# A change to a kernel

A Trainium2 kernel in Tile for eight cores. Each change is traced through the code before it is run; then its result is given, and at the end why.

## The inputs

From the reference program:

~~~python
D_MODEL = 2048
BATCH = 1
SEQ = 256
DEPTH = 2
N_MIXERS = 2
N_A = (DEPTH + N_MIXERS - 1) // N_MIXERS
N_B = DEPTH // N_MIXERS
EPS = 1e-6
ROPE_THETA = 10000.0
A_HEADS = 16
A_HEAD_DIM = D_MODEL // A_HEADS
A_Q_WIDTH = A_HEADS * A_HEAD_DIM
IDX_HEADS = 16
IDX_DIM = 64
TOPK_MAX = 256
Q_BLOCK = 128
A_OFF_K = A_Q_WIDTH
A_OFF_V = A_OFF_K + A_HEAD_DIM
A_OFF_QI = A_OFF_V + A_HEAD_DIM
A_OFF_KI = A_OFF_QI + IDX_HEADS * IDX_DIM
A_OFF_WI = A_OFF_KI + IDX_DIM
A_IN = A_OFF_WI + IDX_HEADS
B_HEADS = 8
B_V_DIM = D_MODEL // B_HEADS
B_QK_DIM = B_V_DIM // 2
CHUNK = 64
B_OFF_K = B_HEADS * B_QK_DIM
B_OFF_V = 2 * B_HEADS * B_QK_DIM
B_OFF_O = B_OFF_V + B_HEADS * B_V_DIM
B_OFF_G = B_OFF_O + B_HEADS * B_V_DIM
B_IN = B_OFF_G + 2 * B_HEADS
M_INIT = -1e30
D_FF = 5632
CONV_WIDTH = 3
kernel_name = "hybrid_dsa_mlstm_convffn"
_drawn_inputs = setup_float32
def setup_float32(seed: int = 0) -> dict:
    key = jax.random.key(0)
    ks = jax.random.split(key, 20)
    def nrm(k, shape, scale):
        return jax.random.normal(k, shape, jnp.float32) * scale
    x = nrm(ks[0], (BATCH, SEQ, D_MODEL), 1.0)
    a_norm = 1.0 + nrm(ks[1], (N_A, D_MODEL), 0.02)
    a_w_in = nrm(ks[2], (N_A, D_MODEL, A_IN), D_MODEL ** -0.5)
    a_q_gain = 1.0 + nrm(ks[3], (N_A, A_HEAD_DIM), 0.02)
    a_k_gain = 1.0 + nrm(ks[4], (N_A, A_HEAD_DIM), 0.02)
    a_idx_k_gain = 1.0 + nrm(ks[5], (N_A, IDX_DIM), 0.02)
    a_w_out = nrm(ks[6], (N_A, A_Q_WIDTH, D_MODEL), A_Q_WIDTH ** -0.5)
    b_norm = 1.0 + nrm(ks[7], (N_B, D_MODEL), 0.02)
    b_w_in = nrm(ks[8], (N_B, D_MODEL, B_IN), D_MODEL ** -0.5)
    b_gate_bias = jnp.concatenate([nrm(ks[9], (N_B, B_HEADS), 0.1),
                                   3.0 + nrm(ks[10], (N_B, B_HEADS), 0.1)], axis=-1)
    b_head_norm = 1.0 + nrm(ks[11], (N_B, B_HEADS * B_V_DIM), 0.02)
    b_w_out = nrm(ks[12], (N_B, B_HEADS * B_V_DIM, D_MODEL), (B_HEADS * B_V_DIM) ** -0.5)
    f_norm = 1.0 + nrm(ks[13], (DEPTH, D_MODEL), 0.02)
    f_w_up = nrm(ks[14], (DEPTH, D_MODEL, 2 * D_FF), D_MODEL ** -0.5)
    f_conv_w = nrm(ks[15], (DEPTH, CONV_WIDTH, D_FF), CONV_WIDTH ** -0.5)
    f_conv_b = nrm(ks[16], (DEPTH, D_FF), 0.02)
    f_w_down = nrm(ks[17], (DEPTH, D_FF, D_MODEL), D_FF ** -0.5)
    return {"x": x, "a_norm": a_norm, "a_w_in": a_w_in, "a_q_gain": a_q_gain,
            "a_k_gain": a_k_gain, "a_idx_k_gain": a_idx_k_gain, "a_w_out": a_w_out,
            "b_norm": b_norm, "b_w_in": b_w_in, "b_gate_bias": b_gate_bias,
            "b_head_norm": b_head_norm, "b_w_out": b_w_out,
            "f_norm": f_norm, "f_w_up": f_w_up, "f_conv_w": f_conv_w,
            "f_conv_b": f_conv_b, "f_w_down": f_w_down}
def setup_float32(seed=0):
    import zlib
    import numpy as np
    out = dict(_drawn_inputs(seed))
    spreads = {}
    factors = {'a_q_gain': 8.0, 'a_k_gain': 8.0, 'b_norm': 2.98, 'b_head_norm': 6.492, 'f_conv_b': 3.277}
    for name, (base, spread) in spreads.items():
        noise = np.random.default_rng([zlib.crc32(name.encode()), seed]).standard_normal(out[name].shape)
        drawn = base * np.exp(spread * noise) if base else spread * noise
        out[name] = __import__('jax').numpy.asarray(drawn.astype(out[name].dtype))
    for name, factor in factors.items():
        out[name] = (out[name] * factor).astype(out[name].dtype)
    return out
def setup_inputs():
    return {k: jnp.asarray(v).astype(jnp.bfloat16) for k, v in setup_float32(0).items()}
~~~

## The kernel

This version passes the check below. Parts that the changes do not touch are left out, as marked.

~~~python
import contextlib
import ml_dtypes
import numpy as np
import concourse.bass as bass
import concourse.tile as tile
from concourse import mybir
BF = mybir.dt.bfloat16
F32 = mybir.dt.float32
F16 = mybir.dt.float16
I32 = mybir.dt.int32
A = mybir.AluOpType
AF = mybir.ActivationFunctionType
AX = mybir.AxisListType
C8 = ("core_a", "core_b", "hbm")
NEG = -1.0e30
REPL = -3.0e38
EPS = 1e-6
NSEM = 48
def input_shard_spec():
    return {
        "f_conv_w": (None, None, C8),
        "f_conv_b": (None, C8),
        "f_norm": (None, C8),
        "b_norm": (None, C8),
        "b_head_norm": (None, C8),
        "f_w_down": (None, C8, None),
        "a_w_out": (None, None, C8),
        "b_w_out": (None, None, C8),
    }
def _rope(dim):
    inv = (1.0 / (np.float32(10000.0) ** (np.arange(0, dim, 2, dtype=np.float32) / np.float32(dim)))).astype(np.float32)
    ang = np.arange(256, dtype=np.float32)[:, None] * inv[None, :]
    c, s = np.cos(ang).astype(np.float32), np.sin(ang).astype(np.float32)
    cc = np.concatenate([c, c], 1)
    ss = np.concatenate([-s, s], 1)
    both = np.stack([cc, ss])
    return both.reshape(2, 2, 128, dim).transpose(2, 0, 1, 3).reshape(128, -1)
# ... lines 38 to 55 left out
def _core_consts():
    p = np.arange(128)
    a = p % 16
    out = np.zeros((8, 128, 4), np.float32)
    for c in range(8):
        out[c, :, 0] = (a // 8) * 64 + 8 * c + a % 8
        out[c, :, 1] = 16 * c + a
        out[c, :, 2] = p - 8 * c
        out[c, :, 3] = p - 16 * c
    return out.reshape(8 * 128, 4)
def kernel(tc, ins, outs):
    with contextlib.ExitStack() as es:
        _kernel(tc, ins, outs, es)
def _kernel(tc, ins, outs, es):
    nc = tc.nc
    V, S, G, T = nc.vector, nc.scalar, nc.gpsimd, nc.tensor
# ... lines 72 to 77 left out
    K = es.enter_context(tc.sbuf_pool(name="konst", bufs=1))
    W = es.enter_context(tc.sbuf_pool(name="wts", bufs=1))
    X = es.enter_context(tc.sbuf_pool(name="exch", bufs=1))
    Y = es.enter_context(tc.sbuf_pool(name="act", bufs=2))
    Y1 = es.enter_context(tc.sbuf_pool(name="act1", bufs=1))
    pa_cm = tc.sbuf_pool(name="phase_a", bufs=1)
    YA = pa_cm.__enter__()
    PP = es.enter_context(tc.psum_pool(name="pp", bufs=1))
    NB = {"mm": 3, "sm": 3, "ap": 2}
    def psum(shape, dt, name, tag):
        return PP.tile(shape, dt, name=name, tag=tag, bufs=NB[tag])
    es.enter_context(tc.manual_schedule())
    SEG0 = [(0, 64), (64, 64), (128, 128)]
    SEG1 = [(0, 128), (128, 128)]
    q_rx = [X.tile([128, 2, 8, 16], F16, name=f"q_rx{b}") for b in (0, 1)]
    i_rx = [X.tile([128, 8, 16], F32, name=f"i_rx{b}") for b in (0, 1)]
    kv_rx = [X.tile([128, 8, 32], F32, name=f"kv_rx{b}") for b in (0, 1)]
    kw_rx = [X.tile([128, 8, 10], F32, name=f"kw_rx{b}") for b in (0, 1)]
    o_rx = [X.tile([128, 8, 16, n // 8], BF, name=f"o_rx{s}") for s, (_, n) in enumerate(SEG0)]
    m0 = X.tile([128, 8, 2, 128], BF, name="m_rx0")
    hA = [X.tile([128, 8, 2, n], BF, name=f"hA{s}") for s, (_, n) in enumerate(SEG0)]
    hB = [X.tile([128, 8, 2, 128], BF, name=f"hB{b}") for b in (0, 1)]
    hC0 = X.tile([128, 8, 2, 128], BF, name="hC0")
    sA = [X.tile([8, n], F32, name=f"sA{s}") for s, (_, n) in enumerate(SEG0)]
    sB = [X.tile([8, 128], F32, name=f"sB{b}") for b in (0, 1)]
    sC = [X.tile([8, 128], F32, name=f"sC{b}") for b in (0, 1)]
    rA = [[X.tile([128, 8, n], BF, name=f"rA{s}{t}") for t in (0, 1)] for s, (_, n) in enumerate(SEG0)]
    rC0 = [X.tile([128, 8, 128], BF, name=f"rC0{t}") for t in (0, 1)]
# ... lines 106 to 109 left out
    r_rx = [rA, [rC0, rA[2]]]
    hist = []
    def wload(o, i, depth=3):
        ins_ = nc.sync.dma_start(out=o, in_=i)
        if len(hist) >= depth:
            tc.add_manual_dep(
                ins_.ins, hist[-depth].ins.name,
                mybir.DependencyInfo(mybir.DependencyClass.Sync, mybir.DependencyReason.DATA),
                reason="dma queue depth",
            )
        hist.append(ins_)
        return ins_
    x = ins["x"]
    xv = x[0, :, :].rearrange("(b p) f -> p b f", p=128)
    xt = [YA.tile([128, 2048], BF, name="xt0"), W.tile([128, 2048], BF, name="xt1", tag="dn0")]
    rows = YA.tile([24, 128], BF, name="rows")
    cb = K.tile([128, cnp.shape[1]], BF, name="cb")
# ... lines 127 to 134 left out
    aws = [W.tile([128, 4, 426], BF, name=f"w_in{c}", tag=f"dn{c + 1}") for c in range(4)]
# ... lines 136 to 140 left out
    gq = YA.tile([128, 128], BF, name="gq")
    nc.sync.dma_start(out=gq[:], in_=ins["a_q_gain"][0, :].partition_broadcast(128))
    gk = YA.tile([128, 128], BF, name="gk")
    nc.sync.dma_start(out=gk[:], in_=ins["a_k_gain"][0, :].partition_broadcast(128))
    rope_a = YA.tile([128, 2, 2, 128], F32, name="rope_a")
# ... lines 146 to 150 left out
    ccore = K.tile([128, 4], F32, name="ccore")
    nc.sync.dma_start(out=ccore[:], in_=cc_dram[bass.ds(pid * 128, 128), :])
    rope_i = K.tile([128, 2, 2, 64], F32, name="rope_i")
    nc.sync.dma_start(out=rope_i[:].rearrange("p a b c -> p (a b c)"), in_=ri_dram[:, :])
    nc.sync.dma_start(out=cb[:, 128:], in_=c_dram[:, 128:])
    gi = YA.tile([128, 64], BF, name="gi")
# ... lines 157 to 159 left out
    xs = YA.tile([128, 2, 256], BF, name="xs")
    wload(xs[:], xv[:, :, bass.ds(pid * 256, 256)])
    crow = YA.tile([8, 704], BF, name="crow")
    wload(crow[0:6, :], ins["f_conv_w"][:, :, :].rearrange("l t c -> (l t) c"))
    wload(crow[6:8, :], ins["f_conv_b"][:, :])
    hg = YA.tile([128, 256], BF, name="hg")
    wload(hg[:], ins["b_head_norm"][0, :].partition_broadcast(128))
    gbias = YA.tile([128, 16], BF, name="gbias")
    wload(gbias[:], ins["b_gate_bias"][0, :].partition_broadcast(128))
    wo_a = W.tile([128, 16, 256], BF, name="w_o", tag="w_o")
    def load_wo(w, src):
        for k0 in (0, 4, 8, 12):
            wload(w[:, k0 : k0 + 4, :], src[0, k0 * 128 : (k0 + 4) * 128, :].rearrange("(k p) c -> p k c", p=128))
    up_w = {}
    dn_w = {}
    UP_W = (640, 512, 256)
    def load_up(l, rest=None):
        src = ins["f_w_up"][l, :, :].rearrange("(k p) c -> p k c", p=128)
        if not rest:
            up_w[l] = [W.tile([128, 16, w], BF, name=f"up{l}_{c}", tag=f"up{c}") for c, w in enumerate(UP_W)]
        t0, t1, t2 = up_w[l]
        if not rest:
            for k in range(0, 16, 2):
                wload(t0[:, k : k + 2, :], src[:, k : k + 2, bass.ds(pid * 704 + 64, 640)])
        if rest is False:
            return
        for k in range(0, 16, 2):
            if k % 8 == 0:
                wload(t1[:, k : k + 8, 0:64], src[:, k : k + 8, bass.ds(pid * 704, 64)])
            wload(t1[:, k : k + 2, 64:512], src[:, k : k + 2, bass.ds(pid * 704 + 5632, 448)])
        for k in range(0, 16, 4):
            wload(t2[:, k : k + 4, :], src[:, k : k + 4, bass.ds(pid * 704 + 5632 + 448, 256)])
    def up_lhs(l, j, k):
        c, o = (0, j) if j < 5 else (1, j - 5) if j < 9 else (2, j - 9)
        return up_w[l][c][:, k, o * 128 : (o + 1) * 128]
    def load_dn(l):
        dn_w[l] = []
        for c in range(6):
            t = W.tile([128, 2048], BF, name=f"dn{l}_{c}", tag=f"dn{c}")
            n = 128 if c < 5 else 64
            r0 = 64 + c * 128 if c < 5 else 0
            if c == 5:
                G.memset(t[64:128, :], 0.0)
            for h in (0, 1024):
                wload(t[0:n, h : h + 1024], ins["f_w_down"][l, r0 : r0 + n, h : h + 1024])
            dn_w[l].append(t)
    idb, _, _, _, iota, q0c, q1c, _ = [cb[:, a:b] for a, b in coff]
    warm = K.tile([128, 512], BF, name="warm")
    V.memset(warm[:], 0.0)
    eps = K.tile([128, 1], F32, name="eps")
    V.memset(eps[:], EPS)
    def heat(n, w=512):
        ps = psum([128, 512], F32, "heat", "sm")
        for _ in range(n):
            T.matmul(ps[:, 0:w], warm[:, 0:128], warm[:, 0:w], start=True, stop=True)
    NLE, GEL = "natural_log_exp_and_others", "gelu_and_others"
    cur_table = [None]
    def table(name):
        if cur_table[0] != name:
            S.preload_act_table_set(name)
            cur_table[0] = name
    table(NLE)
    heat(8)
    idh = K.tile([128, 128], F16, name="idh")
    V.tensor_copy(idh[:], idb)
    onef = K.tile([128, 128], F32, name="onef")
    V.memset(onef[:], 1.0)
    oneb = K.tile([128, 1], BF, name="oneb")
# ... lines 228 to 230 left out
    gains = K.tile([128, 24], F32, name="gains")
    V.tensor_copy(gains[:, 0:22], gps[:, 0:22])
    def f32_of(i, name):
        a, b = coff[i]
        t = K.tile([128, b - a], F32, name=name)
        G.tensor_copy(t[:], cb[:, a:b])
        return t[:]
    ident = f32_of(0, "identf")
    def tables(gain, name, blocks, pool=None):
        d = gain.shape[1]
        rp = rope_a if d == 128 else rope_i
        gf = YA.tile([128, d], F32, name=f"gf_{name}")
        G.tensor_copy(gf[:], gain)
        ta = YA.tile([128, 2, d], F32, name=f"ta_{name}")
        tb = YA.tile([128, 2, d], F32, name=f"tb_{name}")
# ... lines 246 to 251 left out
    tq = tables(gq[:], "q", (0, 1))
    tk = tables(gk[:], "k", (0, 1))
    cmask = [YA.tile([128, 128], F32, name=f"cmask{b}") for b in (0, 1)]
    tsel = [YA.tile([128, 128], F32, name=f"tsel{b}") for b in (0, 1)]
    cst = {}
    def mid_consts():
        for b in (0, 1):
            V.tensor_scalar(cmask[b][:], iota, ccore[:, b : b + 1], NEG, A.is_gt, A.mult)
            V.tensor_scalar(tsel[b][:], (q0c, q1c)[b], ccore[:, 2 + b : 3 + b], None, A.is_equal)
        cst["ti"] = tables(gi[:], "i", (0, 1))
        cst["sel"] = f32_of(3, "self")
        cst["hm"] = f32_of(7, "hmf")
    def late_consts():
        cst["triu"] = f32_of(1, "triuf")
        cst["cneg"] = f32_of(2, "cnegf")
        tps = psum([128, 6, 8], BF, "tps", "sm")
        for i in range(6):
            n, o = (128, 64 + i * 128) if i < 5 else (64, 0)
            T.transpose(tps[0:n, i, :], crow[0:8, o : o + n], idb[0:8, 0:8])
        V.tensor_copy(taps[:, 0:5, :], tps[:, 0:5, :])
        V.tensor_copy(taps[0:64, 5, :], tps[0:64, 5, :])
        G.tensor_copy(hgf[:], hg[:])
        for j in (0, 1):
            G.tensor_copy(gb2[:, j : j + 1], gbias[:, bass.ds(pidp + 8 * j, 1)])
    taps = K.tile([128, 6, 8], F32, name="taps")
    V.memset(taps[:], 0.0)
    hgf = K.tile([128, 256], F32, name="hgf")
    gb2 = K.tile([128, 2], F32, name="gb2")
    def rsq(dst, src, scale):
        n = src.shape[0]
        table(NLE)
        S.activation(dst, src, AF.Ln, scale=scale, bias=eps[0:n, :])
        S.activation(dst, dst, AF.Exp, scale=-0.5)
    hT = Y1.tile([128, 2, 256], F32, name="hT")
    coll = es.enter_context(tc.collective(replica_groups=[list(range(8))], shared_outs=shared, sems=NSEM))
    sem_i = [0]
    def exchange(dst, src, kind, pat):
        s = coll.sems[sem_i[0]]
        sem_i[0] += 1
        inc = coll.remote_dma_broadcast_einops(dst, src, remote_sem=s, **{kind: pat})
        coll.wait_inc(s, inc, acquire=[dst])
    class Lane:
        def __init__(self, gen, t):
            self.gen, self.t, self.done = gen, t, False
    clock = [0.0]
    lanes = []
    def spawn(gen, delay=0):
        l = Lane(gen, clock[0] + delay)
        lanes.append(l)
        return l
    def step(l):
        try:
            r = next(l.gen)
        except StopIteration:
            l.done = True
            lanes.remove(l)
            return
        l.t = max(l.t, clock[0]) + r
    def pump(until, skip=None):
        while True:
            c = [l for l in lanes if l.t <= until and not l.gen.gi_running]
            if not c:
                break
            l = min(c, key=lambda l: l.t)
            clock[0] = max(clock[0], l.t)
            step(l)
        clock[0] = max(clock[0], until)
    def join(l):
        while not l.done:
            c = [q for q in lanes if not q.gen.gi_running]
            q = min(c, key=lambda q: q.t)
            clock[0] = max(clock[0], q.t)
            step(q)
    def main(gen):
        for dt in gen:
            pump(clock[0] + dt)
    xsq = W.tile([128, 2048], BF, name="xsq", tag="up1")
    xhl1 = W.tile([128, 16, 256], BF, name="xhl1", tag="up2")
    xhi0 = YA.tile([128, 16, 128], F16, name="xhi0")
    xlo0 = W.tile([128, 16, 128], BF, name="xlo0", tag="dn5")
    xhi = lambda b, k: xhl1[:, k, 0:128].bitcast(F16) if b else xhi0[:, k, :]
    xlo = lambda b, k: xhl1[:, k, 128:256] if b else xlo0[:, k, :]
    rs_x = YA.tile([128, 2], F32, name="rs_x")
    def x_prep(b):
        for g in range(4):
            ps = psum([128, 4, 128], BF, "xps", "mm")
            for j in range(4):
                k = 4 * g + j
                T.transpose(ps[:, j, :], xt[b][:, k * 128 : (k + 1) * 128], idb)
            for j in range(4):
                k = 4 * g + j
                S.activation(xhi(b, k), ps[:, j, :], AF.Copy, scale=gains[:, k : k + 1])
                V.scalar_tensor_tensor(xlo(b, k), ps[:, j, :], gains[:, k : k + 1], xhi(b, k), A.mult, A.subtract)
            yield 1050
        xss = YA.tile([128, 2], F32, name=f"xss{b}")
        for h in (0, 1):
            hs = slice(h * 1024, (h + 1) * 1024)
            S.activation(xsq[:, hs], xt[b][:, hs], AF.Square, accum_out=xss[:, h : h + 1])
            yield 200
        sm = YA.tile([128, 1], F32, name=f"xsm{b}")
        V.tensor_tensor(sm[:], xss[:, 0:1], xss[:, 1:2], A.add)
        rsq(rs_x[:, b : b + 1], sm[:], 1.0 / 2048)
    def in_proj_q(b):
        ps = psum([128, 288], F32, "apq", "ap")
        for k in range(16):
            T.matmul(ps[:], xhi(b, k), aws[k // 4][:, k % 4, 0:288], start=(k == 0), stop=(k == 15))
        return ps
    def in_proj_i(b):
        ps = psum([128, 138], F32, "api", "ap")
        for k in range(16):
            w = aws[k // 4][:, k % 4, 288:426]
            T.matmul(ps[:], xhi(b, k), w, start=(k == 0), stop=False)
            T.matmul(ps[:], xlo(b, k), w, start=False, stop=(k == 15))
        return ps
    ow = lambda b, t: t.rearrange("p (f s a) -> p s f a", f=2, s=8) if b == 0 else t.rearrange("p (s f a) -> p s f a", f=2, s=8)
    ov = lambda t: t.rearrange("p s (f a) -> p s f a", f=2)
    def post_q(b, ps):
        rs = rs_x[:, b : b + 1]
        kvs = YA.tile([128, 32], F32, name="kvs")
        S.activation(kvs[:], ps[:, 256:288], AF.Copy, scale=rs)
        exchange(kv_rx[b][:], kvs[:], "repeat", "R p f -> S p R f")
        sq = YA.tile([128, 2, 128], BF, name="qsq")
        qss = YA.tile([128, 2], F32, name="qss")
        for h in (0, 1):
            S.activation(sq[:, h, :], ps[:, h * 128 : (h + 1) * 128], AF.Square, scale=rs, accum_out=qss[:, h : h + 1])
        f = YA.tile([128, 2], F32, name="qf")
        rsq(f[:], qss[:], 1.0 / 128)
        qv = ps[:, 0:256].rearrange("p (h d) -> p h d", h=2)
        bc = lambda t, sl, n: t[:, b, sl].unsqueeze(1).to_broadcast([128, 2, n])
        t1 = YA.tile([128, 2, 128], F32, name="qt1")
        t2 = YA.tile([128, 2, 128], F32, name="qt2")
        qr = YA.tile([128, 2, 128], F16, name="qr")
        lo, hi = slice(0, 64), slice(64, 128)
        V.scalar_tensor_tensor(t1[:], qv, rs, bc(tq[0], slice(0, 128), 128), A.mult, A.mult)
        V.scalar_tensor_tensor(t2[:, :, lo], qv[:, :, hi], rs, bc(tq[1], lo, 64), A.mult, A.mult)
        V.scalar_tensor_tensor(t2[:, :, hi], qv[:, :, lo], rs, bc(tq[1], hi, 64), A.mult, A.mult)
        V.tensor_tensor(t1[:], t1[:], t2[:], A.add)
        yield 1400
        V.tensor_tensor(qr[:], t1[:], f[:].unsqueeze(2).to_broadcast([128, 2, 128]), A.mult)
        yield 400
        tx = YA.tile([128, 8, 2, 16], F16, name="qtx")
        tp = psum([128, 2, 128], F16, "qtp", "sm")
        for h in (0, 1):
            T.transpose(tp[:, h, :], qr[:, h, :], idh[:])
        V.tensor_copy(ov(tx[:, :, 0, :]), ow(b, tp[:, 0, :]))
        S.activation(ov(tx[:, :, 1, :]), ow(b, tp[:, 1, :]), AF.Copy)
        exchange(q_rx[b][:], tx[:], "rearrange", "R p S g a -> S p g R a")
    def post_i(b, ps):
        rs = rs_x[:, b : b + 1]
        kws = YA.tile([128, 10], F32, name="kws")
        S.activation(kws[:], ps[:, 128:138], AF.Copy, scale=rs)
        exchange(kw_rx[b][:], kws[:], "repeat", "R p f -> S p R f")
        tii = YA.tile([128, 8, 16], F32, name="qti")
        i1 = YA.tile([128, 2, 64], F32, name="it1")
        i2 = YA.tile([128, 2, 64], F32, name="it2")
        pv = ps[:, 0:128].rearrange("p (h d) -> p h d", h=2)
        ri = lambda c, sl, n: rope_i[:, c, b, sl].unsqueeze(1).to_broadcast([128, 2, n])
        l, h = slice(0, 32), slice(32, 64)
        V.scalar_tensor_tensor(i1[:], pv, rs, ri(0, slice(0, 64), 64), A.mult, A.mult)
        V.scalar_tensor_tensor(i2[:, :, l], pv[:, :, h], rs, ri(1, l, 32), A.mult, A.mult)
        V.scalar_tensor_tensor(i2[:, :, h], pv[:, :, l], rs, ri(1, h, 32), A.mult, A.mult)
        V.tensor_tensor(i1[:], i1[:], i2[:], A.add)
        yield 1000
        ip = psum([128, 128], F32, "itp", "sm")
        T.transpose(ip[:], i1[:].rearrange("p h d -> p (h d)"), ident)
        V.tensor_copy(ov(tii[:]), ow(b, ip[:]))
        exchange(i_rx[b][:], tii[:], "rearrange", "R p S a -> S p R a")
    kT = YA.tile([128, 256], F16, name="kT")
    kiT = YA.tile([128, 256], F32, name="kiT")
    v_s = YA.tile([128, 2, 128], BF, name="v_s")
    wi_s = YA.tile([128, 2, 16], F32, name="wi_s")
    def keys(b):
        rx = kv_rx[b]
        ss = YA.tile([128, 1], F32, name="kss")
        t0 = YA.tile([128, 4, 32], BF, name="kt0")
        S.activation(t0[:], rx[:, 0:4, :], AF.Square, accum_out=ss[:])
        f = YA.tile([128, 1], F32, name="kf")
        rsq(f[:], ss[:], 1.0 / 128)
        t1 = YA.tile([128, 4, 32], F32, name="kt1")
        t2 = YA.tile([128, 4, 32], F32, name="kt2")
        ko = YA.tile([128, 128], F16, name="ko")
        rr = lambda t: t.rearrange("p (r c) -> p r c", c=32)
        V.tensor_tensor(t1[:], rx[:, 0:4, :], rr(tk[0][:, b, :]), A.mult)
        V.tensor_tensor(t2[:, 0:2, :], rx[:, 2:4, :], rr(tk[1][:, b, 0:64]), A.mult)
        V.tensor_tensor(t2[:, 2:4, :], rx[:, 0:2, :], rr(tk[1][:, b, 64:128]), A.mult)
        V.tensor_tensor(t1[:], t1[:], t2[:], A.add)
        yield 900
        V.tensor_scalar(ko[:], t1[:].rearrange("p r c -> p (r c)"), f[:], None, A.mult)
        S.activation(v_s[:, b, :].rearrange("p (r c) -> p r c", r=4), rx[:, 4:8, :], AF.Copy)
        yield 300
        kp = psum([128, 128], F16, "kkp", "sm")
        T.transpose(kp[:], ko[:], idh[:])
        S.activation(kT[:, b * 128 : (b + 1) * 128], kp[:], AF.Copy)
        yield 400
    def keys_i(b):
        rx = kw_rx[b]
        kw = YA.tile([128, 80], F32, name="kw")
        V.tensor_copy(kw[:].rearrange("p (r c) -> p r c", r=8), rx[:])
        V.tensor_scalar(wi_s[:, b, :], kw[:, 64:80], 1.0 / 32, None, A.mult)
        yield 200
        ss = YA.tile([128, 1], F32, name="kiss")
        t00 = YA.tile([128, 64], BF, name="kt00")
        S.activation(t00[:], kw[:, 0:64], AF.Square, accum_out=ss[:])
        f = YA.tile([128, 1], F32, name="kif")
        rsq(f[:], ss[:], 1.0 / 64)
        ki = YA.tile([128, 2, 64], F32, name="ki")
        u1 = YA.tile([128, 64], F32, name="ku1")
        u2 = YA.tile([128, 64], F32, name="ku2")
        ti = cst["ti"]
        V.tensor_tensor(u1[:], kw[:, 0:64], ti[0][:, b, :], A.mult)
        V.tensor_tensor(u2[:, 0:32], kw[:, 32:64], ti[1][:, b, 0:32], A.mult)
        V.tensor_tensor(u2[:, 32:64], kw[:, 0:32], ti[1][:, b, 32:64], A.mult)
        V.tensor_tensor(u1[:], u1[:], u2[:], A.add)
        yield 800
        V.tensor_scalar(ki[:], u1[:].unsqueeze(1).to_broadcast([128, 2, 64]), f[:], None, A.mult)
        yield 300
        ip = psum([128, 128], F32, "kip", "sm")
        T.transpose(ip[:], ki[:].rearrange("p h d -> p (h d)"), ident)
        V.tensor_copy(kiT[:, b * 128 : (b + 1) * 128], ip[:])
        yield 500
    def logits(b):
        nk = 128 * (b + 1)
        lp = psum([128, 2, 256], F32, "lgp", "sm")
        for g in (0, 1):
            T.matmul(lp[:, g, 0:nk], q_rx[b][:, g, :, :].rearrange("p r a -> p (r a)"), kT[:, 0:nk], start=True, stop=True)
        lg = YA.tile([128, 2, 256], F32, name="lg")
        if b:
            S.activation(lg[:, :, 0:128], lp[:, :, 0:128], AF.Copy)
        d0 = nk - 128
        V.tensor_tensor(lg[:, :, d0:nk], lp[:, :, d0:nk], cmask[b][:].unsqueeze(1).to_broadcast([128, 2, 128]), A.add)
        return lg
    def softmax_pv(b, lg, s, half):
        nk = 128 * (b + 1)
        c = 128.0 ** -0.5
        mx = YA.tile([128, 2], F32, name="smx")
        V.tensor_reduce(mx[:], lg[:, :, 0:nk], AX.X, A.max)
        yield 400 * (b + 1)
        V.tensor_scalar(mx[:], mx[:], -c, None, A.mult)
        pe = YA.tile([128, 2, 256], F32, name="pe")
        sm = YA.tile([128, 2], F32, name="ssm")
        for g in (0, 1):
            table(NLE)
            table(NLE)
            S.activation(pe[:, g, 0:nk], lg[:, g, 0:nk], AF.Exp, scale=c, bias=mx[:, g : g + 1], accum_out=sm[:, g : g + 1])
        yield 800 + 250 * b
        V.reciprocal(sm[:], sm[:])
        yield 200
        pn = YA.tile([128, 2, 256], BF, name="pn")
        V.tensor_tensor(pn[:, :, 0:nk], pe[:, :, 0:nk], sm[:].unsqueeze(2).to_broadcast([128, 2, nk]), A.mult)
        yield 400 * (b + 1)
        tp = psum([128, 2, 2, 128], BF, "ptp", "sm")
        pt = YA.tile([128, 2, 2, 128], BF, name="pt")
        for j in range(b + 1):
            for g in (0, 1):
                T.transpose(tp[:, j, g, :], pn[:, g, j * 128 : (j + 1) * 128], idb)
        V.tensor_copy(pt[:, 0 : b + 1, :, :], tp[:, 0 : b + 1, :, :])
        yield 600
        op = psum([128, 2, 128], F32, "avp", "sm")
        for j in range(b + 1):
            T.matmul(op[:], v_s[:, j, :], pt[:, j, :, :], start=(j == 0), stop=(j == b))
        n = SEG0[s][1] // 8
        osb = YA.tile([128, 8, 2, n], BF, name=f"osb{s}")
        src = op[:].rearrange("p g (r a) -> p r g a", r=8)
        V.tensor_copy(osb[:], src if half is None else src[:, :, :, half * 8 : half * 8 + 8])
        exchange(o_rx[s][:], osb[:].rearrange("p r g a -> p (r g) a"), "repeat", "R p h a -> S p R h a")
        yield 500
    def topk(b, out_):
        nk = 128 * (b + 1)
        wp = psum([128, 16], F32, "wps", "sm")
        T.matmul(wp[:], tsel[b][:], wi_s[:, b, :], start=True, stop=True)
        wq = YA.tile([128, 2], F32, name="wq")
        wt = YA.tile([128, 16], F32, name="wt")
        for g in (0, 1):
            V.tensor_tensor_reduce(wt[:], wp[:], cst["hm"][:, g * 16 : (g + 1) * 16], 1.0, 0.0, A.mult, A.add, wq[:, g : g + 1])
        yield 300
        rel = YA.tile([128, 2, 256], F32, name="rel")
        for g in (0, 1):
            sp = psum([128, 256], F32, "isp", "sm")
            lhs = i_rx[b][g * 64 : (g + 1) * 64, :, :].rearrange("p r a -> p (r a)")
            T.matmul(sp[:, 0:nk], lhs, kiT[g * 64 : (g + 1) * 64, 0:nk], start=True, stop=True)
            V.tensor_scalar(rel[:, g, 0:nk], sp[:, 0:nk], 0.0, wq[:, g : g + 1], A.max, A.mult)
        yield 900 + 400 * b
        scp = psum([128, 256], F32, "scp", "sm")
        for g in (0, 1):
            T.matmul(scp[:, 0:nk], cst["sel"], rel[:, g, 0:nk], start=(g == 0), stop=(g == 1))
        wk = YA.tile([128, 256], F32, name="wk")
        if b:
            S.activation(wk[:, 0:128], scp[:, 0:128], AF.Copy)
        d0 = nk - 128
        V.tensor_tensor(wk[:, d0:nk], scp[:, d0:nk], cmask[b][:], A.add)
        yield 700 + 400 * b
        mx = YA.tile([128, 8], F32, name="mx8")
        for _ in range(8):
            V.max(mx[:], wk[:, 0:nk])
            V.match_replace(wk[:, 0:nk], mx[:], wk[:, 0:nk], REPL)
            yield 660 + 260 * b
        V.tensor_scalar(wk[:, 0:nk], wk[:, 0:nk], -2.0e38, NEG, A.is_gt, A.mult)
        yield 200
        out_.append(wk)
    def xs_prep():
        for t in (0, 1):
            ps = psum([128, 2, 128], BF, "xsp", "sm")
            for b in (0, 1):
                T.transpose(ps[:, b, :], xs[:, b, t * 128 : (t + 1) * 128], idb)
            S.activation(hT[:, t, :], ps[:].rearrange("p b c -> p (b c)"), AF.Copy)
            yield 500
    def hslice(seg):
        return hT[:, :, seg[0] : seg[0] + seg[1]]
    rbs = {}
    def send_h(i, s, seg, gcol, rows_):
        n = seg[1]
        hs = Y.tile([128, 2, 128], BF, name="hs")[:, :, 0:n]
        sq = Y.tile([128, 2, 128], BF, name="hsq")[:, :, 0:n]
        hb = hslice(seg)
        V.tensor_tensor(hs, hb, gains[:, gcol : gcol + 2].unsqueeze(2).to_broadcast([128, 2, n]), A.mult)
        exchange(h_rx[i][s][:], hs, "repeat", "R p t c -> S p R t c")
        S.activation(sq, hb, AF.Square)
        yield 500
        sp = psum([1, 128], F32, "hsp", "sm")
        for t in (0, 1):
            T.matmul(sp[:, 0:n], oneb[:], sq[:, t, :], start=(t == 0), stop=(t == 1))
        sr = Y.tile([1, 128], F32, name="hsr")
        S.activation(sr[:, 0:n], sp[:, 0:n], AF.Copy)
        exchange(s_rx[i][s][:], sr[:, 0:n], "repeat", "R p c -> S (R p) c")
        if rows_:
            rbs[i, s] = spawn(row_rstd(i, s, n), 2600)
        yield 2200
    rbt = {}
    def row_rstd(i, s, n):
        ps = psum([128, 128], F32, "rrp", "sm")
        T.matmul(ps[:, 0:n], onef[0:8, :], s_rx[i][s][:], start=True, stop=True)
        v = Y.tile([128, 128], F32, name="rv")[:, 0:n]
        rsq(v, ps[:, 0:n], 1.0 / 2048)
        rbt[i, s] = v
        yield 500
    def out_proj(seg, w, rhs):
        n = seg[1]
        ps = psum([128, 2, n], F32, "ops", "mm")
        for t in (0, 1):
            for k in range(16):
                T.matmul(ps[:, t, :], w[:, k, t * 128 : (t + 1) * 128], rhs(k), start=(k == 0), stop=(k == 15))
        hb = hslice(seg)
        V.tensor_tensor(hb, ps[:], hb, A.add)
        yield 32 * n / 1.95 + 400
    Gt = [Y1.tile([128, 6, 130], F16, name=f"G{b}") for b in (0, 1)]
# ... lines 597 to 599 left out
    KORD = (0, 1, 5, 2, 3, 4)
    def ffn_up(l, i, s, seg):
        n = seg[1]
        hx = h_rx[i][s]
        g = Gt[gi_[0] % 2]
        gi_[0] += 1
        if seg[0] == 0:
            G.memset(g[:, :, 0:2], 0.0)
        else:
            pg, pn_ = gprev[0]
            G.tensor_copy(g[:, :, 0:2], pg[:, :, pn_ : pn_ + 2])
        gprev[0] = (g, n)
        G.memset(g[64:128, 5, 2 : 2 + n], 0.0)
        vt = Y.tile([128, 6, 128], F16, name="vt")
        G.memset(vt[64:128, 5, 0:n], 0.0)
        ct = Y.tile([128, 6, 128], F16, name="ct")
        at = Y.tile([128, 6, 128], BF, name="at")
        ats[l, s] = at
        gs_ = slice(2, 2 + n)
        def conv(j):
            w = lambda t: taps[:, j, 3 * l + t : 3 * l + t + 1]
            c = ct[:, j, 0:n]
            S.activation(c, g[:, j, 0:n], AF.Identity, scale=w(0), bias=taps[:, j, 6 + l : 7 + l])
            V.scalar_tensor_tensor(c, g[:, j, 1 : 1 + n], w(1), c, A.mult, A.add)
            V.scalar_tensor_tensor(c, g[:, j, 2 : 2 + n], w(2), c, A.mult, A.add)
        for gi2, grp in enumerate(((0, 1, 2, 3), (4, 5, 6, 7), (8, 9, 10))):
            ps = psum([128, 4, n], F32, "ups", "mm")
            for q, j in enumerate(grp):
                for k in range(16):
                    T.matmul(ps[:, q, :], up_lhs(l, j, k), hx[:, k // 2, k % 2, :], start=(k == 0), stop=(k == 15))
                    if k % 8 == 7:
                        yield 8 * n / 1.95
            if (i, s) not in rbt:
                join(rbs[i, s])
            rb = rbt[i, s]
            rbb = lambda m: rb.unsqueeze(1).to_broadcast([128, m, n])
            if gi2 == 0:
                V.tensor_tensor(g[:, 0:4, gs_], ps[:], rbb(4), A.mult)
                table(GEL)
                for j in range(4):
                    conv(j)
                table(GEL)
                S.activation(ct[:, 0:4, 0:n], ct[:, 0:4, 0:n], AF.Gelu)
            elif gi2 == 1:
                V.tensor_tensor(g[:, 4, gs_], ps[:, 0, :], rb, A.mult)
                V.tensor_tensor(g[0:64, 5, gs_], ps[0:64, 1, :], rb[0:64, :], A.mult)
                V.tensor_tensor(vt[0:64, 5, 0:n], ps[64:128, 1, :], rb[64:128, :], A.mult)
                V.tensor_tensor(vt[:, 0:2, 0:n], ps[:, 2:4, :], rbb(2), A.mult)
                V.tensor_tensor(at[:, 0:2, 0:n], ct[:, 0:2, 0:n], vt[:, 0:2, 0:n], A.mult)
                for j in (4, 5):
                    conv(j)
                table(GEL)
                S.activation(ct[:, 4:6, 0:n], ct[:, 4:6, 0:n], AF.Gelu)
                V.tensor_tensor(at[:, 5, 0:n], ct[:, 5, 0:n], vt[:, 5, 0:n], A.mult)
            else:
                V.tensor_tensor(vt[:, 2:5, 0:n], ps[:, 0:3, :], rbb(3), A.mult)
                V.tensor_tensor(at[:, 2:5, 0:n], ct[:, 2:5, 0:n], vt[:, 2:5, 0:n], A.mult)
    def ffn_down(l, s, seg, sums):
        n = seg[1]
        at = ats[l, s]
        for t in (0, 1):
            tx = Y.tile([128, 8, n], BF, name=f"dtx{n}")
            for q in (0, 1):
                ps = psum([128, 4, n], F32, "dps", "mm")
                for c in KORD:
                    for r in range(4):
                        o = ((4 * q + r) * 2 + t) * 128
                        T.matmul(ps[:, r, :], dn_w[l][c][:, o : o + 128], at[:, c, 0:n], start=(c == KORD[0] and r == 0), stop=(c == KORD[-1] and r == 3))
                    yield 4 * n / 1.95
                if q:
                    S.activation(tx[:, 4:8, :], ps[:], AF.Copy)
                else:
                    V.tensor_copy(tx[:, 0:4, :], ps[:])
            exchange(r_rx[l][s][t][:], tx[:], "rearrange", "R p S f -> S p R f")
            sums.append(spawn(ffn_sum(l, s, seg, t), 3200))
    def ffn_sum(l, s, seg, t):
        n = seg[1]
        sm = Y.tile([128, 128], F32, name="fsm")[:, 0:n]
        V.tensor_reduce(sm, r_rx[l][s][t][:].rearrange("p r c -> p c r"), AX.X, A.add)
        hb = hT[:, t, seg[0] : seg[0] + n]
        V.tensor_tensor(hb, hb, sm, A.add)
        yield 1500
    qT = Y1.tile([128, 256], BF, name="m_q")
    kTm = Y1.tile([128, 256], BF, name="m_k")
    vm = Y1.tile([128, 2, 257], BF, name="m_v")
    lfs = Y1.tile([128, 2], F32, name="m_lf")
    gB0 = Y1.tile([128, 128], F32, name="m_gB")
    M0 = Y1.tile([128, 1], F32, name="m_M0")
    ybl = []
    def open_b():
        pa_cm.__exit__(None, None, None)
        ybl.append(es.enter_context(tc.sbuf_pool(name="phase_b", bufs=2)))
    def load_b():
        bw = ybl[0].tile([128, 16, 784], BF, name="w_in_b", bufs=1)
# ... lines 694 to 700 left out
        bg = ybl[0].tile([128, 16, 2], BF, name="bg", bufs=1)
        bo = W.tile([128, 16, 256], BF, name="w_o_b", tag="w_o")
        load_wo(bo, ins["b_w_out"])
        return bw, bg, bo
    def own_gates(bw, bg):
        for j in (0, 1):
            G.tensor_copy(bg[:, :, j : j + 1], bw[:, :, bass.ds(pidp + (768 + 8 * j), 1)])
    def b_mixer(b, bw, bg):
        YB = ybl[0]
# ... lines 710 to 712 left out
        col = lambda nm, w=1: YB.tile([128, w], F32, name=nm)
# ... lines 714 to 718 left out
        ps = psum([128, 2, 128], F32, "bqk", "ap")
# ... lines 720 to 725 left out
        rs = col("rs")
# ... lines 727 to 757 left out
        dg = YB.tile([128, 128], F32, name="dg")
# ... lines 759 to 765 left out
        D = YB.tile([128, 256], F32, name="D")
# ... lines 767 to 786 left out
        st = YB.tile([128, 256], BF, name="st")
# ... lines 788 to 792 left out
        go = YB.tile([128, 256], F32, name="go")
# ... lines 794 to 798 left out
        sT = YB.tile([128, 2, 128], BF, name="sT")
# ... lines 800 to 815 left out
        nsq = YB.tile([128, 256], BF, name="nsq")
# ... lines 817 to 822 left out
        ho = YB.tile([128, 256], BF, name="ho")
# ... lines 824 to 828 left out
        hot = YB.tile([128, 2, 128], BF, name="hot")
        V.tensor_copy(hot[:], tp[:])
        exchange(m_dst[b], hot[:].rearrange("p t c -> p (t c)"), "repeat", "R p c -> S p R c")
        yield 3300
    m_dst = [m0[:].rearrange("p r t c -> p r (t c)"), o_rx[2][:].rearrange("p r h a -> p r (h a)")]
    m_rhs = lambda b: (lambda k: m_dst[b][:, k // 2, (k % 2) * 128 : (k % 2) * 128 + 128])
    o_rhs = lambda s: (lambda k: o_rx[s][:, :, k, :])
    def finish(b):
        fs = Y.tile([128, 256], BF, name="fs")
        tp = psum([128, 2, 128], F32, "fsp", "sm")
        for t in (0, 1):
            T.transpose(tp[:, t, :], hT[:, t, b * 128 : (b + 1) * 128], ident)
        V.tensor_copy(fs[:], tp[:].rearrange("p t c -> p (t c)"))
        fr = hB[b][:].rearrange("p r t c -> p r (t c)")
        exchange(fr, fs[:], "repeat", "R p c -> S p R c")
        nc.sync.dma_start(out=out[0, b * 128 : (b + 1) * 128, :], in_=hB[b][:].rearrange("p r t c -> p (r t c)"))
        yield 100
    load_wo(wo_a, ins["a_w_out"])
    load_up(0, False)
    ev = {}
    def lane0():
        yield 4500
        yield from x_prep(0)
        pq = in_proj_q(0)
        yield 900
        yield from post_q(0, pq)
        mid_consts()
        ev["i"] = spawn(lane0i(), 300)
        yield 1200
        yield from keys(0)
        yield 500
        ev["lg0"] = logits(0)
        yield 500
        yield from softmax_pv(0, ev["lg0"], 0, 0)
        ev["sm0"] = True
        yield 2400
        yield from xs_prep()
        yield from out_proj(SEG0[0], wo_a, o_rhs(0))
        yield from send_h(0, 0, SEG0[0], 16, True)
    def lane0i():
        pi = in_proj_i(0)
        yield 1800
        yield from post_i(0, pi)
        ev["x1"] = spawn(lane1(), 0)
        yield 1000
        yield from keys_i(0)
        yield 300
        o = []
        yield from topk(0, o)
        while "sm0" not in ev:
            yield 200
        lg = ev["lg0"]
        V.tensor_tensor(lg[:, :, 0:128], lg[:, :, 0:128], o[0][:, 0:128].unsqueeze(1).to_broadcast([128, 2, 128]), A.add)
        yield 300
        yield from softmax_pv(0, lg, 1, 1)
        ev["sm1"] = True
        yield 2400
        yield from out_proj(SEG0[1], wo_a, o_rhs(1))
        yield from send_h(0, 1, SEG0[1], 16, True)
    def lane1():
        yield 2000
        yield from x_prep(1)
        pq = in_proj_q(1)
        yield 2400
        yield from post_q(1, pq)
        pi = in_proj_i(1)
        load_up(0, True)
        load_dn(0)
        yield 2300
        yield from post_i(1, pi)
        yield 500
        yield from keys(1)
        yield 300
        yield from keys_i(1)
        o = []
        while "sm1" not in ev:
            yield 200
        yield from topk(1, o)
        lg = logits(1)
        yield 900
        V.tensor_tensor(lg[:], lg[:], o[0][:].unsqueeze(1).to_broadcast([128, 2, 256]), A.add)
        yield 600
        yield from softmax_pv(1, lg, 2, None)
        yield 3000
        yield from out_proj(SEG0[2], wo_a, o_rhs(2))
        yield from send_h(0, 2, SEG0[2], 16, True)
    L0 = spawn(lane0())
    join(L0)
    late_consts()
    main(ffn_up(0, 0, 0, SEG0[0]))
    join(ev["i"])
    main(ffn_up(0, 0, 1, SEG0[1]))
    sums = []
    main(ffn_down(0, 0, SEG0[0], sums))
    main(ffn_down(0, 1, SEG0[1], sums))
    join(ev["x1"])
    open_b()
    bw, bg, bo = load_b()
    def chain(b, sums_):
        for l in sums_:
            while not l.done:
                yield 200
        yield from send_h(1, b, SEG1[b], 20, False)
        yield 800
        if b == 0:
            own_gates(bw, bg)
        yield from b_mixer(b, bw, bg)
        yield from out_proj(SEG1[b], bo, m_rhs(b))
        yield from send_h(2, b, SEG1[b], 18, True)
    B0 = spawn(chain(0, sums))
    main(ffn_up(0, 0, 2, SEG0[2]))
    load_up(1)
    sums = []
    main(ffn_down(0, 2, SEG0[2], sums))
    load_dn(1)
    B1 = spawn(chain(1, sums))
    join(B0)
    main(ffn_up(1, 2, 0, SEG1[0]))
    sums = []
    main(ffn_down(1, 0, SEG1[0], sums))
    def tail(b, sums_):
        for l in sums_:
            while not l.done:
                yield 200
        yield from finish(b)
# ... lines 954 to 956 left out
    sums = []
# ... lines 958 to 961 left out
~~~

## The check

Each version is built for the chip and then run in the instruction-level simulator with its race detector on. The run must end, and the outputs must be finite and agree with the reference within bounds. A version can fail by a data race, a semaphore race, a deadlock, NaN or inf, wrong values, a read of memory that it has not written, or a refusal by the build. The simulator fills memory that was never written with NaN and refuses most reads of bytes that still belong to an earlier tile. Tile gives a tile its slot at its first write; tiles of one tag take their slots in the order in which the code first writes them, while other ready work may be reordered; a deadlock over slots is found when the kernel is built.

## Change 1, to the kernel above

~~~diff
--- before.py
+++ after.py
@@ -192,22 +192,23 @@
     def up_lhs(l, j, k):
         c, o = (0, j) if j < 5 else (1, j - 5) if j < 9 else (2, j - 9)
         return up_w[l][c][:, k, o * 128 : (o + 1) * 128]
+    dn5 = W.tile([128, 2048], BF, name="dn5", tag="dn5")
     def load_dn(l):
         dn_w[l] = []
-        for c in range(6):
-            t = W.tile([128, 2048], BF, name=f"dn{l}_{c}", tag=f"dn{c}")
+        for c in (0, 1, 5, 2, 3, 4):
+            t = dn5 if c == 5 else W.tile([128, 2048], BF, name=f"dn{l}_{c}", tag=f"dn{c}")
             n = 128 if c < 5 else 64
             r0 = 64 + c * 128 if c < 5 else 0
-            if c == 5:
-                G.memset(t[64:128, :], 0.0)
             for h in (0, 1024):
                 wload(t[0:n, h : h + 1024], ins["f_w_down"][l, r0 : r0 + n, h : h + 1024])
-            dn_w[l].append(t)
+            dn_w[l].append((c, t))
+        dn_w[l] = [t for _, t in sorted(dn_w[l], key=lambda q: q[0])]
     idb, _, _, _, iota, q0c, q1c, _ = [cb[:, a:b] for a, b in coff]
     warm = K.tile([128, 512], BF, name="warm")
     V.memset(warm[:], 0.0)
     eps = K.tile([128, 1], F32, name="eps")
     V.memset(eps[:], EPS)
+    G.memset(dn5[64:128, :], 0.0)
     def heat(n, w=512):
         ps = psum([128, 512], F32, "heat", "sm")
         for _ in range(n):
@@ -325,13 +326,22 @@
     def main(gen):
         for dt in gen:
             pump(clock[0] + dt)
-    xsq = W.tile([128, 2048], BF, name="xsq", tag="up1")
-    xhl1 = W.tile([128, 16, 256], BF, name="xhl1", tag="up2")
     xhi0 = YA.tile([128, 16, 128], F16, name="xhi0")
-    xlo0 = W.tile([128, 16, 128], BF, name="xlo0", tag="dn5")
-    xhi = lambda b, k: xhl1[:, k, 0:128].bitcast(F16) if b else xhi0[:, k, :]
-    xlo = lambda b, k: xhl1[:, k, 128:256] if b else xlo0[:, k, :]
+    xlo0 = hB[0][:].rearrange("p r t c -> p (r t) c")
+    xhi = lambda k: xhi0[:, k, :]
+    xlo = lambda k: xlo0[:, k, :]
     rs_x = YA.tile([128, 2], F32, name="rs_x")
+    def x_sq(b):
+        xss = YA.tile([128, 2], F32, name=f"xss{b}")
+        for h in (0, 1):
+            hs = slice(h * 1024, (h + 1) * 1024)
+            junk = rC0[h][:].rearrange("p r c -> p (r c)")
+            V.tensor_tensor_reduce(junk, xt[b][:, hs], xt[b][:, hs], 1.0, 0.0, A.mult, A.add, xss[:, h : h + 1])
+            yield 1100
+        sm = YA.tile([128, 1], F32, name=f"xsm{b}")
+        V.tensor_tensor(sm[:], xss[:, 0:1], xss[:, 1:2], A.add)
+        xsm[b] = sm
+    xsm = {}
     def x_prep(b):
         for g in range(4):
             ps = psum([128, 4, 128], BF, "xps", "mm")
@@ -340,28 +350,22 @@
                 T.transpose(ps[:, j, :], xt[b][:, k * 128 : (k + 1) * 128], idb)
             for j in range(4):
                 k = 4 * g + j
-                S.activation(xhi(b, k), ps[:, j, :], AF.Copy, scale=gains[:, k : k + 1])
-                V.scalar_tensor_tensor(xlo(b, k), ps[:, j, :], gains[:, k : k + 1], xhi(b, k), A.mult, A.subtract)
+                S.activation(xhi(k), ps[:, j, :], AF.Copy, scale=gains[:, k : k + 1])
+            for j in range(4):
+                k = 4 * g + j
+                V.scalar_tensor_tensor(xlo(k), ps[:, j, :], gains[:, k : k + 1], xhi(k), A.mult, A.subtract)
             yield 1050
-        xss = YA.tile([128, 2], F32, name=f"xss{b}")
-        for h in (0, 1):
-            hs = slice(h * 1024, (h + 1) * 1024)
-            S.activation(xsq[:, hs], xt[b][:, hs], AF.Square, accum_out=xss[:, h : h + 1])
-            yield 200
-        sm = YA.tile([128, 1], F32, name=f"xsm{b}")
-        V.tensor_tensor(sm[:], xss[:, 0:1], xss[:, 1:2], A.add)
-        rsq(rs_x[:, b : b + 1], sm[:], 1.0 / 2048)
     def in_proj_q(b):
         ps = psum([128, 288], F32, "apq", "ap")
         for k in range(16):
-            T.matmul(ps[:], xhi(b, k), aws[k // 4][:, k % 4, 0:288], start=(k == 0), stop=(k == 15))
+            T.matmul(ps[:], xhi(k), aws[k // 4][:, k % 4, 0:288], start=(k == 0), stop=(k == 15))
         return ps
     def in_proj_i(b):
         ps = psum([128, 138], F32, "api", "ap")
         for k in range(16):
             w = aws[k // 4][:, k % 4, 288:426]
-            T.matmul(ps[:], xhi(b, k), w, start=(k == 0), stop=False)
-            T.matmul(ps[:], xlo(b, k), w, start=False, stop=(k == 15))
+            T.matmul(ps[:], xhi(k), w, start=(k == 0), stop=False)
+            T.matmul(ps[:], xlo(k), w, start=False, stop=(k == 15))
         return ps
     ow = lambda b, t: t.rearrange("p (f s a) -> p s f a", f=2, s=8) if b == 0 else t.rearrange("p (s f a) -> p s f a", f=2, s=8)
     ov = lambda t: t.rearrange("p s (f a) -> p s f a", f=2)
@@ -370,21 +374,22 @@
         kvs = YA.tile([128, 32], F32, name="kvs")
         S.activation(kvs[:], ps[:, 256:288], AF.Copy, scale=rs)
         exchange(kv_rx[b][:], kvs[:], "repeat", "R p f -> S p R f")
-        sq = YA.tile([128, 2, 128], BF, name="qsq")
+        qe = YA.tile([128, 2, 128], F32, name="qe")
+        S.activation(qe[:], ps[:, 0:256].rearrange("p (h d) -> p h d", h=2), AF.Copy, scale=rs)
+        sq = rA[2][0][:, 0:2, :]
         qss = YA.tile([128, 2], F32, name="qss")
         for h in (0, 1):
-            S.activation(sq[:, h, :], ps[:, h * 128 : (h + 1) * 128], AF.Square, scale=rs, accum_out=qss[:, h : h + 1])
+            S.activation(sq[:, h, :], qe[:, h, :], AF.Square, accum_out=qss[:, h : h + 1])
         f = YA.tile([128, 2], F32, name="qf")
         rsq(f[:], qss[:], 1.0 / 128)
-        qv = ps[:, 0:256].rearrange("p (h d) -> p h d", h=2)
         bc = lambda t, sl, n: t[:, b, sl].unsqueeze(1).to_broadcast([128, 2, n])
         t1 = YA.tile([128, 2, 128], F32, name="qt1")
         t2 = YA.tile([128, 2, 128], F32, name="qt2")
         qr = YA.tile([128, 2, 128], F16, name="qr")
         lo, hi = slice(0, 64), slice(64, 128)
-        V.scalar_tensor_tensor(t1[:], qv, rs, bc(tq[0], slice(0, 128), 128), A.mult, A.mult)
-        V.scalar_tensor_tensor(t2[:, :, lo], qv[:, :, hi], rs, bc(tq[1], lo, 64), A.mult, A.mult)
-        V.scalar_tensor_tensor(t2[:, :, hi], qv[:, :, lo], rs, bc(tq[1], hi, 64), A.mult, A.mult)
+        V.tensor_tensor(t1[:], qe[:], bc(tq[0], slice(0, 128), 128), A.mult)
+        V.tensor_tensor(t2[:, :, lo], qe[:, :, hi], bc(tq[1], lo, 64), A.mult)
+        V.tensor_tensor(t2[:, :, hi], qe[:, :, lo], bc(tq[1], hi, 64), A.mult)
         V.tensor_tensor(t1[:], t1[:], t2[:], A.add)
         yield 1400
         V.tensor_tensor(qr[:], t1[:], f[:].unsqueeze(2).to_broadcast([128, 2, 128]), A.mult)
@@ -657,21 +662,41 @@
     def ffn_down(l, s, seg, sums):
         n = seg[1]
         at = ats[l, s]
-        for t in (0, 1):
-            tx = Y.tile([128, 8, n], BF, name=f"dtx{n}")
-            for q in (0, 1):
-                ps = psum([128, 4, n], F32, "dps", "mm")
-                for c in KORD:
-                    for r in range(4):
-                        o = ((4 * q + r) * 2 + t) * 128
-                        T.matmul(ps[:, r, :], dn_w[l][c][:, o : o + 128], at[:, c, 0:n], start=(c == KORD[0] and r == 0), stop=(c == KORD[-1] and r == 3))
-                    yield 4 * n / 1.95
-                if q:
-                    S.activation(tx[:, 4:8, :], ps[:], AF.Copy)
-                else:
-                    V.tensor_copy(tx[:, 0:4, :], ps[:])
-            exchange(r_rx[l][s][t][:], tx[:], "rearrange", "R p S f -> S p R f")
-            sums.append(spawn(ffn_sum(l, s, seg, t), 3200))
+        R = 512 // n
+        grp = [(t, q) for t in (0, 1) for q in range(8 // R)]
+        pss, txs = {}, {}
+        early = KORD[:3]
+        def part(g, cs):
+            t, q = g
+            if g not in pss:
+                pss[g] = psum([128, R, n], F32, "dps", "mm")
+            ps = pss[g]
+            for c in cs:
+                for r in range(R):
+                    o = ((R * q + r) * 2 + t) * 128
+                    T.matmul(ps[:, r, :], dn_w[l][c][:, o : o + 128], at[:, c, 0:n], start=(c == KORD[0] and r == 0), stop=(c == KORD[-1] and r == R - 1))
+                yield 512 / 1.95
+        def close(g):
+            t, q = g
+            if q == 0:
+                txs[t] = Y.tile([128, 8, n], BF, name=f"dtx{n}")
+            tx = txs[t]
+            if R == 8:
+                S.activation(tx[:, 0:4, :], pss[g][:, 0:4, :], AF.Copy)
+                V.tensor_copy(tx[:, 4:8, :], pss[g][:, 4:8, :])
+            elif q:
+                S.activation(tx[:, 4:8, :], pss[g][:], AF.Copy)
+            else:
+                V.tensor_copy(tx[:, 0:4, :], pss[g][:])
+            if q == 8 // R - 1:
+                exchange(r_rx[l][s][t][:], tx[:], "rearrange", "R p S f -> S p R f")
+                sums.append(spawn(ffn_sum(l, s, seg, t), 3400))
+        yield from part(grp[0], early)
+        for i, g in enumerate(grp):
+            if i + 1 < len(grp):
+                yield from part(grp[i + 1], early)
+            yield from part(g, KORD[3:])
+            close(g)
     def ffn_sum(l, s, seg, t):
         n = seg[1]
         sm = Y.tile([128, 128], F32, name="fsm")[:, 0:n]
@@ -844,35 +869,37 @@
         nc.sync.dma_start(out=out[0, b * 128 : (b + 1) * 128, :], in_=hB[b][:].rearrange("p r t c -> p (r t c)"))
         yield 100
     load_wo(wo_a, ins["a_w_out"])
-    load_up(0, False)
+    load_up(0)
     ev = {}
     def lane0():
         yield 4500
+        spawn(x_sq(0), 0)
+        yield 10
         yield from x_prep(0)
         pq = in_proj_q(0)
-        yield 900
+        rsq(rs_x[:, 0:1], xsm[0][:], 1.0 / 2048)
+        yield 2400
+        pi = in_proj_i(0)
+        ev["i"] = spawn(lane0i(pi), 2450)
         yield from post_q(0, pq)
+        yield 100
         mid_consts()
-        ev["i"] = spawn(lane0i(), 300)
-        yield 1200
+        yield 1300
         yield from keys(0)
         yield 500
         ev["lg0"] = logits(0)
-        yield 500
+        yield 700
         yield from softmax_pv(0, ev["lg0"], 0, 0)
         ev["sm0"] = True
-        yield 2400
-        yield from xs_prep()
+        yield 3400
         yield from out_proj(SEG0[0], wo_a, o_rhs(0))
         yield from send_h(0, 0, SEG0[0], 16, True)
-    def lane0i():
-        pi = in_proj_i(0)
-        yield 1800
+    def lane0i(pi):
         yield from post_i(0, pi)
         ev["x1"] = spawn(lane1(), 0)
-        yield 1000
+        yield 2500
         yield from keys_i(0)
-        yield 300
+        yield 700
         o = []
         yield from topk(0, o)
         while "sm0" not in ev:
@@ -882,44 +909,46 @@
         yield 300
         yield from softmax_pv(0, lg, 1, 1)
         ev["sm1"] = True
-        yield 2400
+        yield 3400
         yield from out_proj(SEG0[1], wo_a, o_rhs(1))
         yield from send_h(0, 1, SEG0[1], 16, True)
     def lane1():
-        yield 2000
         yield from x_prep(1)
+        spawn(x_sq(1), 0)
+        yield 1300
         pq = in_proj_q(1)
         yield 2400
+        rsq(rs_x[:, 1:2], xsm[1][:], 1.0 / 2048)
+        pi = in_proj_i(1)
+        load_dn(0)
         yield from post_q(1, pq)
-        pi = in_proj_i(1)
-        load_up(0, True)
-        load_dn(0)
-        yield 2300
         yield from post_i(1, pi)
+        yield from xs_prep()
         yield 500
         yield from keys(1)
         yield 300
         yield from keys_i(1)
+        late_consts()
+        yield 300
         o = []
+        yield from topk(1, o)
         while "sm1" not in ev:
             yield 200
-        yield from topk(1, o)
         lg = logits(1)
         yield 900
         V.tensor_tensor(lg[:], lg[:], o[0][:].unsqueeze(1).to_broadcast([128, 2, 256]), A.add)
         yield 600
         yield from softmax_pv(1, lg, 2, None)
-        yield 3000
+        yield 3400
         yield from out_proj(SEG0[2], wo_a, o_rhs(2))
         yield from send_h(0, 2, SEG0[2], 16, True)
     L0 = spawn(lane0())
     join(L0)
-    late_consts()
+    sums = []
     main(ffn_up(0, 0, 0, SEG0[0]))
+    main(ffn_down(0, 0, SEG0[0], sums))
     join(ev["i"])
     main(ffn_up(0, 0, 1, SEG0[1]))
-    sums = []
-    main(ffn_down(0, 0, SEG0[0], sums))
     main(ffn_down(0, 1, SEG0[1], sums))
     join(ev["x1"])
     open_b()
~~~

### Trace

1. Hunks in order.
 - `load_dn`: one shared tile `dn5` (tag dn5), load order 0,1,5,2,3,4, and a single `G.memset(dn5[64:128, :], 0.0)` near the start.
 - `xsq` (tag up1), `xhl1` (tag up2) and the old `xlo0` (tag dn5) go. `xlo0` becomes a view of `hB[0]`, and both blocks share `xhi0`.
 - `x_sq` is a new lane with junk in `rC0[h]`; `rsq(rs_x...)` moves to the callers.
 - `post_q`: PSUM is copied to `qe`, and the square's junk goes to `rA[2][0][:, 0:2, :]`.
 - `ffn_down`: groups of R = 512 // n, tag "mm", early and late parts interleaved.
 - Lanes: `load_up(0)` in full at once; `in_proj_i(0)` into lane0; `xs_prep` and `late_consts` into lane1; delays changed; `ffn_down(0, 0, ...)` moved up.

2. `dn5`: do rows 64..127 hold zeros for both layers? The loads write `t[0:n]` with n = 64, so the memset rows are never overwritten. Layer 1's load overwrites rows 0..63 after layer 0's reads in code order, and Tile tracks that WAR. The sort by `q[0]` gives `dn_w[l][c]` index c again. Closed.

3. Tags: up1 and up2 now have only the up tiles of each layer, so the full early `load_up(0)` waits on no scratch. dn0 still follows `xt1` and dn1..dn4 follow `aws`. `load_dn(0)` is called after `in_proj_i(1)`, the last reader of `aws`; `xt[1]` is last read by `x_sq(1)` and `x_prep(1)`, whose emission step 6 times.

4. `xlo0` on `hB[0]`: 8*2*128 = 2048 bf16 columns, viewed as 16 x 128, which fits. Can a peer's broadcast into an `hB` buffer meet reads by `in_proj_i(1)`? The h_rx table is partly left out. If `hB[0]` receives `send_h(1, 0, ...)`, the sender has first waited on `ffn_sum` of segments 0 and 1, hence on this core's `ffn_down` sends. Those sends follow matmuls emitted after `in_proj_i(1)`, and the Trainium skill (TensorE) says matmuls start and complete in program order. The chain closes it. `finish` comes later still.

5. Other scratch. `rC0[h]` is [128, 8, 128] = 1024 columns, the width of half of `xt`. `rA[2][0]` with n = 128 gives [128, 2, 128]. Peers write these only after receiving data that depends on `qss` or `xss`, which the same instructions produce. In `ffn_down`, n = 64 gives R = 8, so 8*64 fp32 = 2 KiB, one bank; n = 128 gives R = 4, also 2 KiB. `start` is set once, at c = 0 and r = 0. It clears the bank's bits, so the other column ranges overwrite at first touch, as the skill's PSUM page states. Two groups are open at a time, and "mm" has three slots. Closed.

6. The lanes are emitted by a virtual clock, so the moved calls need times. `join(L0)` always steps the lane with the least t.
 - lane0: 4500, then 4510. `x_prep(0)` has four yields of 1050, reaching 8710. `in_proj_q(0)` and `rsq` follow; `xsm[0]` was set at 4500 + 2200 = 6700, in time. Then 2400 gives 11110.
 - At 11110 `in_proj_i(0)` is emitted and lane0i is set for 13560. `post_q` yields 1400 and 400, reaching 12910; 100 gives 13010 for `mid_consts`; 1300 gives 14310.
 - `keys(0)`, 900 + 300 + 400, reaches 15910; 500 gives 16410 for `logits`; 700 gives 17110. `softmax_pv` has 400 + 800 + 200 + 400 + 600 + 500 = 2900, reaching 20010; 3400 gives 23410.
 - lane0i: at 13560 `post_i(0)` yields 1000; at 14560 it spawns lane1.
 - lane1: 14560 + 4200 = 18760, which spawns `x_sq(1)` (done 20960). Then 1300 gives 20060 and 2400 gives 22460, for `rsq` (in time), `in_proj_i(1)` and `load_dn(0)`. `post_q` adds 1800, reaching 24260; `post_i` adds 1000, reaching 25260.

7. Who writes `hT` before its first read? At 23410 lane0 enters `out_proj(SEG0[0], ...)`, which emits `V.tensor_tensor(hb, ps[:], hb, A.add)` with `hb = hT[:, :, 0:64]`. The only initial writer is `S.activation(hT[:, t, :], ...)` in `xs_prep`. It is now in lane1 after `post_i(1, pi)`, at 25260 for t = 0 and 25760 for t = 1. Nothing makes lane0 wait for it: the removed line `yield from xs_prep()` stood directly before this `out_proj`. So the residual read is emitted 1850 units before the first write, and the printed definition `hT = Y1.tile(...)` writes nothing.

8. Could dependency tracking reorder it? Dependencies follow code order. The add comes first, so `xs_prep`'s write becomes a later write over bytes that the add read and wrote. The scheduler cannot turn that into a producer for the add. The read therefore meets `hT` bytes with no writer. `send_h(0, 0, ...)` at 24860 would then read those sums, also before `xs_prep`; and at 25260 `xs_prep` would wipe the attention result out of columns 0..63.

9. `late_consts` has the same kind of question. In lane1: 25260 + 1000 = 26260; 500 gives 26760; `keys(1)` 1600 gives 28360; 300 gives 28660; `keys_i(1)` 1800 gives 30460. lane0 ends at 23410 + 1450 + 500 + 2200 = 27560. `ffn_up(0, 0, 0, ...)` then spends 8 yields of 8*64/1.95 = 262.6, about 2100, so `conv(0)` is emitted near 29660. It reads `taps` while only `V.memset(taps[:], 0.0)` has written them. That is finite but wrong, a second fault behind the first.

10. The clock depends only on printed constants, and the left-out `b_mixer`, `load_b`, `tables` and `_consts` do not move it in this phase. The `hT` read is certain in every schedule and is met before the `taps` fault. The forecast is a read of never-written memory at the first `out_proj`. If that read were tolerated, NaN would spread through `send_h`, so E is the near alternative.

Verdict before the run: it reads memory that it has not written, or goes out of bounds (chance of passing: 4 in 100).

### Result

The version read memory that it had not written, or went out of bounds.

~~~text
concourse.bass_interp.WorkerFailure: Worker process crashed during simulation: 2 (exit code 1), 4 (exit code 1), 5 (exit code 1), 6 (exit code 1), 7 (exit code 1)
Worker 2 raised RuntimeError: Attempt to read data for sbuf tensor hT_265 (id: 79) accessed memory that's uninitialized
(The other workers' errors are in this exception's `raised`, and on stderr.)
~~~

## Trying a fix

Step 7 found this fault: `hT_265` (id 79), named in Worker 2's line, is the `hT` that `out_proj(SEG0[0], ...)` reads before `xs_prep`. Workers 1, 4, 5, 6 and 7 crashed too, their texts unprinted. Step 9's `taps` slip, from the moved `late_consts`, is mended as well.

~~~diff
--- before.py
+++ after.py
@@ -892,5 +892,6 @@
         yield from softmax_pv(0, ev["lg0"], 0, 0)
         ev["sm0"] = True
-        yield 3400
+        yield 2400
+        yield from xs_prep()
         yield from out_proj(SEG0[0], wo_a, o_rhs(0))
         yield from send_h(0, 0, SEG0[0], 16, True)
@@ -924,10 +925,8 @@
         yield from post_q(1, pq)
         yield from post_i(1, pi)
-        yield from xs_prep()
         yield 500
         yield from keys(1)
         yield 300
         yield from keys_i(1)
-        late_consts()
         yield 300
         o = []
@@ -945,4 +944,5 @@
     L0 = spawn(lane0())
     join(L0)
+    late_consts()
     sums = []
     main(ffn_up(0, 0, 0, SEG0[0]))
~~~

Code order now puts both writes of `hT` before the first `out_proj`, and `taps` before `conv`. Waiting 2400 plus the two yields of 500 keeps lane0 at 23410. lane1 runs 1000 units earlier after `post_i(1)`; its single-slot tiles still follow their earlier readers. No tile is added. What remains is a fault not yet reached, in the reused receive buffers, the interleaved down groups or the left-out mixer lines. Chance of passing: 82 in 100.

The patched version passed the check.

The pass confirms that the two calls, back in their old order, give `hT` and `taps` their values in time; it was not run on a chip. It cures the fault but gives up the moves of `xs_prep` and `late_consts` into lane1. Without `xs_prep`, lane1 would reach `late_consts` at 29460, just before `conv(0)`. "Workers 1, 4, 5, 6 and 7" is false: besides 2, the message lists 4 to 7.

## Why change 1 failed

The rule that decides comes from the message: an add such as `out_proj`'s `V.tensor_tensor` may not read SBUF before it is written. Before the change, `yield from xs_prep()` stood directly before `out_proj` in one generator, so the writer came first whatever the clock said; after the move no event made lane0 wait for lane1.

By the code a chip would be harmed too: the residual would be leftover bytes, and `xs_prep` would afterwards overwrite columns 0..63 and erase the attention result.

The trace in hindsight. The forecast was right. Step 7 decided it, with step 6's times, which recount to 23410 and 25260. The result settles the doubt about whether an unprinted line filled `hT` first: none did. Step 4 rested on the partly left-out h_rx table.

Step 9's second fault recounts: `conv(0)` near 27560 + 2100 = 29660 against `late_consts` at 30460; its wrong values were not run. The patched version does not have it: `late_consts()` stands between `join(L0)` and `ffn_up` again, as in the first passing kernel. lane0 keeps its total, 2400 + 1000 = 3400.

To carry over. When an initialising call moves between generators interleaved by a virtual clock, check that each first write is still emitted before the first read: either an event makes the reading lane wait, or the yields of both lanes, added up, must put the write first. Recheck the other calls in the lane whose total changed, as `late_consts` here.
